# A change to a kernel

A Trainium2 kernel in Tile. Each change is traced through the code before it is run; then its result is given, and at the end why.

## The inputs

From the reference program:

~~~python
D_MODEL = 2048
BATCH = 1
SEQ = 512
DEPTH = 2
DIFF_HEADS = 8
DIFF_QK_DIM = 64
DIFF_V_DIM = 128
DIFF_WIDTH = DIFF_HEADS * DIFF_V_DIM
MLA_HEADS = 8
MLA_Q_RANK = 512
MLA_KV_RANK = 512
MLA_NOPE_DIM = 128
MLA_ROPE_DIM = 64
MLA_V_DIM = 128
MLA_WIDTH = MLA_HEADS * MLA_V_DIM
MIX_WIDTH = DIFF_WIDTH + MLA_WIDTH
IN_SIZES = (
    DIFF_HEADS * 2 * DIFF_QK_DIM,
    DIFF_HEADS * 2 * DIFF_QK_DIM,
    DIFF_WIDTH,
    DIFF_WIDTH,
    MLA_Q_RANK,
    MLA_KV_RANK,
    MLA_ROPE_DIM,
    MLA_WIDTH,
)
IN_WIDTH = sum(IN_SIZES)
ROPE_THETA = 10000.0
NUM_BUCKETS = 32
MAX_DISTANCE = 128
BLOCK_Q = 128
EPS = 1e-6
NEG_INF = -1e30
kernel_name = "hymba_diffattn_mla_hybrid"
_drawn_inputs = setup_inputs
def setup_inputs(seed: int = 0) -> dict:
    key = jax.random.key(seed)
    ks = jax.random.split(key, 12)
    f32 = jnp.float32
    x = jax.random.normal(ks[0], (BATCH, SEQ, D_MODEL), f32)
    norm_g = 1.0 + 0.02 * jax.random.normal(ks[1], (DEPTH, D_MODEL), f32)
    w_in = jax.random.normal(ks[2], (DEPTH, D_MODEL, IN_WIDTH), f32) * D_MODEL ** -0.5
    diff_lambda = 0.1 * jax.random.normal(ks[3], (DEPTH, 4, DIFF_QK_DIM), f32)
    diff_subln_g = 1.0 + 0.02 * jax.random.normal(ks[4], (DEPTH, DIFF_V_DIM), f32)
    rel_bias_table = 0.2 * jax.random.normal(ks[5], (NUM_BUCKETS, DIFF_HEADS), f32)
    mla_q_norm_g = 1.0 + 0.02 * jax.random.normal(ks[6], (DEPTH, MLA_Q_RANK), f32)
    w_uq = jax.random.normal(ks[7], (DEPTH, MLA_Q_RANK, MLA_HEADS * (MLA_NOPE_DIM + MLA_ROPE_DIM)), f32) * MLA_Q_RANK ** -0.5
    mla_kv_norm_g = 1.0 + 0.02 * jax.random.normal(ks[8], (DEPTH, MLA_KV_RANK), f32)
    w_ukv = jax.random.normal(ks[9], (DEPTH, MLA_KV_RANK, MLA_HEADS * (MLA_NOPE_DIM + MLA_V_DIM)), f32) * MLA_KV_RANK ** -0.5
    w_out = jax.random.normal(ks[10], (DEPTH, MIX_WIDTH, D_MODEL), f32) * MIX_WIDTH ** -0.5
    final_norm_g = 1.0 + 0.02 * jax.random.normal(ks[11], (D_MODEL,), f32)
    return {"x": x, "norm_g": norm_g, "w_in": w_in, "diff_lambda": diff_lambda,
            "diff_subln_g": diff_subln_g, "rel_bias_table": rel_bias_table,
            "mla_q_norm_g": mla_q_norm_g, "w_uq": w_uq, "mla_kv_norm_g": mla_kv_norm_g,
            "w_ukv": w_ukv, "w_out": w_out, "final_norm_g": final_norm_g}
def setup_inputs(seed=0):
    import zlib
    import numpy as np
    out = dict(_drawn_inputs(seed))
    spreads = {}
    factors = {'norm_g': 3.019,
     'diff_lambda': 3.331,
     'diff_subln_g': 6.796,
     'mla_q_norm_g': 8.0,
     'mla_kv_norm_g': 8.0,
     'final_norm_g': 2.905}
    for name, (base, spread) in spreads.items():
        noise = np.random.default_rng([zlib.crc32(name.encode()), seed]).standard_normal(out[name].shape)
        drawn = base * np.exp(spread * noise) if base else spread * noise
        out[name] = __import__('jax').numpy.asarray(drawn.astype(out[name].dtype))
    for name, factor in factors.items():
        out[name] = (out[name] * factor).astype(out[name].dtype)
    return out
~~~

## The kernel

This version passes the check below.

~~~python
import math
from contextlib import ExitStack
import concourse.bass as bass
import concourse.tile as tile
from concourse import mybir
from concourse.masks import make_identity
from concourse._compat import with_exitstack
F32 = mybir.dt.float32
F32R = mybir.dt.float32r
AF = mybir.ActivationFunctionType
ALU = mybir.AluOpType
AX = mybir.AxisListType
P = 128
T = 512
D = 2048
KC = D // P
DEPTH = 2
EW = 6208
C_Q, C_K, C_V, C_Z = 0, 1024, 2048, 3072
C_CQ, C_CKV, C_KR, C_ZB = 4096, 4608, 5120, 5184
EPS = 1e-6
NH = 8
MLA_SCALE = 192.0 ** -0.5
MLA_AT = {"S": (2.5, 3.5, 5.5, 7.5), "T": (5, 7, 9.5, 11), "A": (0.5, 1, 1.5, 2)}
DIFF_AT = {"S": (3, 4, 7, 10), "T": (6, 9, 13, 15), "A": (0.5, 1, 1.5, 2), "F": 5}
LAST_AT = {"S": (3, 4, 7, 10), "T": (6, 9, 13, 15), "A": (16.5, 17, 17.5, 18), "F": 20}
MIX_AT = 6
def after(at, n):
    return {k: tuple(v + n for v in vs) if k == "A" else vs + n if k == "F" else vs for k, vs in at.items()}
class WStream:
    def __init__(self, nc, pool, dma_ahead=2, split_ahead=1):
        self.nc, self.pool = nc, pool
        self.descs, self.raw, self.parts = [], {}, {}
        self.nd = self.ns = self.i = 0
        self.da, self.sa = dma_ahead, split_ahead
    def _dma(self, i):
        views, width, _ = self.descs[i]
        r = self.pool.tile([P, 1024], F32, tag="raw", name=f"raw{i}", bufs=2)
        for dst, src in views:
            self.nc.sync.dma_start(out=dst(r), in_=src)
        self.raw[i] = r
    def _split(self, i):
        nc = self.nc
        _, width, kind = self.descs[i]
        r = self.raw.pop(i)
        a = self.pool.tile([P, 1024], F32R, tag="whi", name=f"whi{i}", bufs=2)
        b = self.pool.tile([P, 1024], F32R, tag="wlo", name=f"wlo{i}", bufs=2)
        if kind == "kr":
            for t, k0 in ((a, 0), (b, 8)):
                tv = t.rearrange("p (k s c) -> p k s c", s=2, c=64)
                rv = r.rearrange("p (k c) -> p k c", c=64)[:, k0:k0 + 8, :]
                nc.scalar.copy(out=tv[:, :, 0, :], in_=rv)
                nc.vector.tensor_tensor(out=tv[:, :, 1, :], in0=rv, in1=tv[:, :, 0, :].bitcast(F32), op=ALU.subtract)
        else:
            nc.scalar.copy(out=a[:, :width], in_=r[:, :width])
            nc.vector.tensor_tensor(out=b[:, :width], in0=r[:, :width], in1=a[:, :width].bitcast(F32), op=ALU.subtract)
        self.parts[i] = (a, b)
    def ahead(self):
        while self.nd < min(self.i + self.da, len(self.descs)):
            self._dma(self.nd)
            self.nd += 1
        while self.ns < min(self.i + self.sa, len(self.descs)):
            self._split(self.ns)
            self.ns += 1
    def get(self, ahead=True):
        i = self.i
        self.i += 1
        if ahead:
            self.ahead()
        return self.parts.pop(i)
def run_jobs(ws, jobs, steps):
    steps = sorted(steps, key=lambda s: s[0])
    done = s = 0
    for n, gen in jobs:
        for _ in gen():
            done += 1
            n -= 1
            while s < len(steps) and steps[s][0] <= done:
                steps[s][1]()
                s += 1
        assert n == 0
    for _, f in steps[s:]:
        f()
@with_exitstack
def trunk(ctx, tc, x, norm_g, w_in, diff_lambda, diff_subln_g, rel_bias_table, mla_q_norm_g,
          w_uq, mla_kv_norm_g, w_ukv, w_out, final_norm_g, onehot, tables, out):
    nc = tc.nc
    x2 = x[0]
    out2 = out[0]
    sb = ctx.enter_context(tc.tile_pool(name="sb", bufs=1))
    psum = ctx.enter_context(tc.tile_pool(name="psum", bufs=1, space=bass.MemoryType.PSUM))
    dram = ctx.enter_context(tc.tile_pool(name="dram", bufs=1, space=bass.MemoryType.DRAM))
    ctx.enter_context(tc.manual_schedule(engines={mybir.EngineType.PE}))
    nc.scalar.preload_act_table_set("natural_log_exp_and_others")
    uid = [0]
    def t_(shape, dt, tag, bufs):
        uid[0] += 1
        return sb.tile(shape, dt, tag=tag, name=f"{tag}_{uid[0]}", bufs=bufs)
    def p_(tag, bufs):
        uid[0] += 1
        return psum.tile([P, T], F32, tag=tag, name=f"p{tag}_{uid[0]}", bufs=bufs)
    def tmp():
        return t_([P, T], F32, "tmp", 4)
    def f32(ap):
        return ap.bitcast(F32)
    ws = WStream(nc, sb)
    def b_half(src2d, c0, r0):
        def dst(r):
            return r.rearrange("p (k c) -> p k c", c=P)
        return ([(dst, src2d[r0:r0 + 1024, c0:c0 + P].rearrange("(k p) c -> p k c", p=P))], 1024, "std")
    def b_kouter(src2d, c0, j):
        def dst(r):
            return r.rearrange("p (k c) -> p k c", c=T)
        return ([(dst, src2d[j * 256:(j + 1) * 256, c0:c0 + T].rearrange("(k p) c -> p k c", p=P))], 1024, "std")
    def b_kr(src2d):
        def dst(r):
            return r.rearrange("p (k c) -> p k c", c=64)
        return ([(dst, src2d[:, C_KR:C_KR + 64].rearrange("(k p) c -> p k c", p=P))], 1024, "kr")
    def uq_view(src2d, c0, n):
        return src2d[:, c0:c0 + n].rearrange("(k p) c -> p k c", p=P)
    def b_uq(src2d, j):
        def part(o, n):
            return lambda r: r.rearrange("p (k c) -> p k c", c=256)[:, :, o:o + n]
        return ([(part(0, 192), uq_view(src2d, j * 384, 192)), (part(192, 64), uq_view(src2d, j * 384 + 320, 64))], 1024, "std")
    def b_uk(kv2d, h, uq2d=None):
        def dst(o):
            return lambda r: r[:, o:o + 512].rearrange("p (k c) -> p k c", c=P)
        views = [(dst(0), uq_view(kv2d, h * 256, P))]
        if uq2d is not None:
            views.append((dst(512), uq_view(uq2d, h * 192, P)))
        return (views, 512 * len(views), "std")
    def b_uv(src2d, q, j):
        views = []
        for k in range(2):
            def dst(r, k=k):
                return r[:, k * T:(k + 1) * T].rearrange("p (h c) -> p h c", c=P)
            row = (2 * j + k) * P
            views.append((dst, src2d[row:row + P, q * 1024:(q + 1) * 1024].rearrange("p (h c) -> p h c", c=256)[:, :, P:]))
        return (views, 1024, "std")
    ident = sb.tile([P, P], F32, name="ident")
    make_identity(nc, ident)
    ones = sb.tile([P, P], F32R, name="ones")
    ones_f = sb.tile([P, P], F32, name="ones_f")
    nc.vector.memset(ones_f, 1.0)
    nc.vector.tensor_copy(out=ones, in_=ones_f)
    eps = sb.tile([P, 1], F32, name="eps")
    nc.vector.memset(eps, EPS)
    NG = 32 + 16 + 8 + 8 + 2
    graw = t_([NG, P], F32, "graw", 1)
    nc.sync.dma_start(out=graw[0:32, :], in_=norm_g.rearrange("l (k p) -> (l k) p", p=P))
    nc.sync.dma_start(out=graw[32:48, :], in_=final_norm_g.rearrange("(k p) -> k p", p=P))
    nc.sync.dma_start(out=graw[48:56, :], in_=mla_q_norm_g.rearrange("l (k p) -> (l k) p", p=P))
    nc.sync.dma_start(out=graw[56:64, :], in_=mla_kv_norm_g.rearrange("l (k p) -> (l k) p", p=P))
    nc.sync.dma_start(out=graw[64:66, :], in_=diff_subln_g)
    xt = [None] * KC
    def fetch_x(k):
        xt[k] = t_([P, 4, P], F32, "mb", 8)
        nc.scalar.dma_start(out=xt[k], in_=x2[:, k * P:(k + 1) * P].rearrange("(t p) c -> p t c", p=P))
    for k in range(8):
        fetch_x(k)
    gps = p_("acc", 3)
    nc.tensor.transpose(out=gps[:, :NG], in_=graw, identity=ident[:NG, :NG])
    g = sb.tile([P, NG], F32, name="g")
    nc.vector.tensor_copy(out=g, in_=gps[:, :NG])
    def g_norm(l, k):
        return g[:, l * 16 + k:l * 16 + k + 1]
    def g_fin(k):
        return g[:, 32 + k:33 + k]
    def g_q(l, k):
        return g[:, 48 + l * 4 + k:49 + l * 4 + k]
    def g_kv(l, k):
        return g[:, 56 + l * 4 + k:57 + l * 4 + k]
    lam_init = [0.8 - 0.6 * math.exp(-0.3 * l) for l in range(DEPTH)]
    gsub = sb.tile([P, 2], F32, name="gsub")
    for l in range(DEPTH):
        nc.vector.tensor_scalar(out=gsub[:, l:l + 1], in0=g[:, 64 + l:65 + l], scalar1=1.0 - lam_init[l], scalar2=None, op0=ALU.mult)
    xres = dram.tile([DEPTH, KC, P, T], F32, name="xres")
    xh, xl = [None] * KC, [None] * KC
    def split_into(k, src, scale):
        hi = t_([P, T], F32R, f"xh{k}", 1)
        lo = t_([P, T], F32R, f"xl{k}", 1)
        if scale is None:
            nc.scalar.copy(out=hi, in_=src)
            nc.vector.tensor_tensor(out=lo, in0=src, in1=f32(hi), op=ALU.subtract)
        else:
            nc.scalar.activation(out=hi, in_=src, func=AF.Copy, scale=scale)
            nc.vector.scalar_tensor_tensor(out=lo, in0=src, scalar=scale, in1=f32(hi), op0=ALU.mult, op1=ALU.subtract)
        return hi, lo
    def load_x(k):
        ps = p_("tp", 2)
        for t in range(4):
            nc.tensor.transpose(out=ps[:, t * P:(t + 1) * P], in_=xt[k][:, t, :], identity=ident)
        if k + 8 < KC:
            fetch_x(k + 8)
        xr = t_([P, T], F32, "ma", 8)
        nc.vector.tensor_copy(out=xr, in_=ps)
        nc.gpsimd.dma_start(out=xres[0, k], in_=xr)
        xh[k], xl[k] = split_into(k, xr, g_norm(0, k))
        square_into(xr, k, KC - 1)
    def rsqrt_of(dst, src, n):
        shape = list(dst.shape)
        u, v = (tmp(), tmp()) if shape == [P, T] else [t_(shape, F32, f"rs{i}", 1) for i in range(2)]
        nc.scalar.activation(out=u, in_=src, func=AF.Identity, scale=1.0 / n, bias=eps[:, 0:1])
        nc.scalar.activation(out=dst, in_=u, func=AF.Ln)
        nc.scalar.activation(out=dst, in_=dst, func=AF.Exp, scale=-0.5)
        nc.scalar.activation(out=v, in_=dst, func=AF.Square)
        nc.vector.scalar_tensor_tensor(out=v, in0=u, scalar=-0.5, in1=v, op0=ALU.mult, op1=ALU.mult)
        nc.vector.scalar_tensor_tensor(out=dst, in0=v, scalar=1.5, in1=dst, op0=ALU.add, op1=ALU.mult)
    st = {}
    def square_into(src, i, last):
        sq = tmp() if i else t_([P, T], F32, "gate", 1)
        nc.scalar.activation(out=sq, in_=src, func=AF.Square)
        if i == 0:
            st["sq"] = sq
        else:
            nc.vector.tensor_tensor(out=st["sq"], in0=st["sq"], in1=sq, op=ALU.add)
        if i == last:
            st["sum"] = ones_sum(st["sq"])
    def ones_sum(acc):
        hi = t_([P, T], F32R, "kr", 2)
        lo = t_([P, T], F32R, "kr", 2)
        nc.scalar.copy(out=hi, in_=acc)
        nc.vector.tensor_tensor(out=lo, in0=acc, in1=f32(hi), op=ALU.subtract)
        def mm():
            ps = p_("acc", 3)
            nc.tensor.matmul(ps, ones, hi, start=True, stop=False)
            nc.tensor.matmul(ps, ones, lo, start=False, stop=True)
            return ps
        return mm
    def mm3(acc, wh, wl, rh, rl, first, last):
        nc.tensor.matmul(acc, wh, rh, start=first, stop=False)
        nc.tensor.matmul(acc, wh, rl, start=False, stop=False)
        nc.tensor.matmul(acc, wl, rh, start=False, stop=last)
    def job_proj(src2d, c0, evac, halves=(0, 1)):
        ws.descs += [b_half(src2d, c0, half * 1024) for half in halves]
        def gen():
            acc = p_("acc", 3)
            for i, half in enumerate(halves):
                hi, lo = ws.get()
                for k in range(8):
                    kc = half * 8 + k
                    c = slice(k * P, (k + 1) * P)
                    end = i == 1 and k == 7
                    mm3(acc, hi[:, c], lo[:, c], xh[kc], xl[kc], i == 0 and k == 0, end)
                    if end:
                        evac(acc)
                    if k % 2:
                        yield
        return 8, gen
    def job_kouter(src2d, c0, evac, xload):
        ws.descs += [b_kouter(src2d, c0, j) for j in range(8)]
        def gen():
            accs = [p_("acc", 3), p_("acc", 3), p_("s", 2), p_("s", 2)]
            xload(0)
            xload(1)
            for j in range(8):
                hi, lo = ws.get()
                for kk in range(2):
                    kc = 2 * j + kk
                    if kc + 2 < KC:
                        xload(kc + 2)
                    for i in range(4):
                        c = slice(kk * T + i * P, kk * T + (i + 1) * P)
                        mm3(accs[i], hi[:, c], lo[:, c], xh[kc], xl[kc], kc == 0, kc == KC - 1)
                        if kc == KC - 1:
                            evac(i)(accs[i])
                    yield
        return 16, gen
    def job_kr(src2d, evac):
        ws.descs.append(b_kr(src2d))
        def gen():
            acc = p_("acc", 3)
            ab = ws.get()
            for kc in range(KC):
                w = ab[kc // 8][:, (kc % 8) * P:(kc % 8 + 1) * P]
                nc.tensor.matmul(acc, w, xh[kc], start=kc == 0, stop=False)
                nc.tensor.matmul(acc, w, xl[kc], start=False, stop=kc == KC - 1)
                if kc == KC - 1:
                    evac(acc)
                if kc % 4 == 3:
                    yield
        return 4, gen
    def job_uq(src2d, j, cin):
        ws.descs.append(b_uq(src2d, j))
        def gen():
            hi, lo = ws.get()
            for o, evac in ((P, evac_qr), (0, evac_qn)):
                acc = p_("acc", 3)
                for kc in range(4):
                    c = cin[kc]
                    w = slice(kc * 256 + o, kc * 256 + o + P)
                    mm3(acc, hi[:, w], lo[:, w], c[:, 0, :], c[:, 1, :], kc == 0, kc == 3)
                    if kc == 3:
                        evac(acc)
                    if kc % 2:
                        yield
        return 4, gen
    def job_uk(kv2d, h, ckv, uq2d=None, cq=None):
        ws.descs.append(b_uk(kv2d, h, uq2d))
        def gen():
            hi, lo = ws.get()
            for o, evac, cin in ((0, evac_kn, ckv), (512, evac_qn, cq))[:1 if uq2d is None else 2]:
                acc = p_("acc", 3)
                for kc in range(4):
                    c = cin[kc]
                    w = slice(o + kc * P, o + (kc + 1) * P)
                    mm3(acc, hi[:, w], lo[:, w], c[:, 0, :], c[:, 1, :], kc == 0, kc == 3)
                    if kc == 3:
                        evac(acc)
                    if kc % 2:
                        yield
        return 2 if uq2d is None else 4, gen
    def job_v(blocks, parts, scaled_by):
        ws.descs += blocks
        n = 2 * len(blocks)
        def gen():
            accs = [p_("acc", 3), p_("acc", 3), p_("acc", 3), p_("o", 1)]
            v = t_([P, 2, 4 * T], F32R, "v", 1)
            for j in range(len(blocks)):
                hi, lo = ws.get()
                for kk in range(2):
                    kc = 2 * j + kk
                    xhi, xlo = parts(kc)
                    w = slice(kk * T, (kk + 1) * T)
                    for t in range(4):
                        c = slice(t * P, (t + 1) * P)
                        nc.tensor.matmul(accs[t], xhi[:, c], hi[:, w], start=kc == 0, stop=False)
                        nc.tensor.matmul(accs[t], xhi[:, c], lo[:, w], start=False, stop=False)
                        nc.tensor.matmul(accs[t], xlo[:, c], hi[:, w], start=False, stop=kc == n - 1)
                        if kc == n - 1:
                            vh, vl = v[:, 0, t * T:(t + 1) * T], v[:, 1, t * T:(t + 1) * T]
                            if scaled_by is None:
                                nc.scalar.copy(out=vh, in_=accs[t])
                                nc.vector.tensor_tensor(out=vl, in0=accs[t], in1=f32(vh), op=ALU.subtract)
                            else:
                                r = rstd[1][:, t:t + 1]
                                nc.scalar.activation(out=vh, in_=accs[t], func=AF.Copy, scale=r)
                                nc.vector.scalar_tensor_tensor(out=vl, in0=accs[t], scalar=r, in1=f32(vh), op0=ALU.mult, op1=ALU.subtract)
                        if t % 2:
                            yield
            st["v"] = v
        return 2 * n, gen
    def job_out_half(l, d, accs, ms):
        ws.descs.append(b_half(w_out[l], d * P, 1024))
        def gen():
            accs[d] = p_("acc", 3)
            hi, lo = ws.get()
            for k in range(8):
                c = slice(k * P, (k + 1) * P)
                mm3(accs[d], hi[:, c], lo[:, c], *ms[k], k == 0, False)
                if k % 2:
                    yield
        return 4, gen
    def job_out_rest(l, d, accs, ms, evac):
        ws.descs.append(b_half(w_out[l], d * P, 0))
        def gen():
            hi, lo = ws.get()
            for k in range(8):
                c = slice(k * P, (k + 1) * P)
                mm3(accs[d], hi[:, c], lo[:, c], *ms[8 + k], False, k == 7)
                if k == 7:
                    evac(accs[d])
                if k % 2:
                    yield
        return 4, gen
    def job_out_pair(l, accs, ms, evac):
        ws.descs += [b_half(w_out[l], d * P, 0) for d in range(2)]
        def gen():
            ws_ = [ws.get(), None]
            for d in range(2):
                if d:
                    ws_[1] = ws.get(False)
                for k in range(7):
                    c = slice(k * P, (k + 1) * P)
                    mm3(accs[d], ws_[d][0][:, c], ws_[d][1][:, c], *ms[8 + k], False, False)
                    if k % 2 or k == 6:
                        yield
            for d in range(2):
                c = slice(7 * P, 8 * P)
                mm3(accs[d], ws_[d][0][:, c], ws_[d][1][:, c], *ms[15], False, True)
                evac(d)(accs[d])
            ws.ahead()
            yield
        return 9, gen
    rstd = [None, None]
    def scaled(acc, dst):
        nc.vector.tensor_tensor(out=dst, in0=acc, in1=rstd[0], op=ALU.mult)
    def split2(dst, src):
        nc.scalar.copy(out=dst[:, 0, :], in_=src)
        nc.vector.tensor_tensor(out=dst[:, 1, :], in0=src, in1=f32(dst[:, 0, :]), op=ALU.subtract)
    def evac_c(lst):
        def f(acc):
            ct = t_([P, T], F32, "ma", 8)
            scaled(acc, ct)
            i = len(lst)
            lst.append(ct)
            square_into(ct, i, 3)
        return f
    def finish_c(lst, dst, gfun):
        def f():
            ps = st["sum"]()
            rc = tmp()
            rsqrt_of(rc, ps, 512)
            for i in range(4):
                cn = tmp()
                nc.vector.scalar_tensor_tensor(out=cn, in0=lst[i], scalar=gfun(i), in1=rc, op0=ALU.mult, op1=ALU.mult)
                c = t_([P, 2, T], F32R, "mb", 8)
                split2(c, cn)
                dst.append(c)
        return f
    def rope_shift(src, n):
        rot = tmp()
        for b in range(0, n, 64):
            nc.scalar.activation(out=rot[b:b + 32, :], in_=src[b + 32:b + 64, :], func=AF.Copy, scale=-1.0)
            nc.scalar.copy(out=rot[b + 32:b + 64, :], in_=src[b:b + 32, :])
        return rot
    def rope(src, n):
        rot = rope_shift(src, n)
        a = tmp()
        nc.vector.tensor_tensor(out=a[:n], in0=src[:n], in1=st["cos"][:n], op=ALU.mult)
        nc.vector.tensor_tensor(out=rot[:n], in0=rot[:n], in1=st["sin"][:n], op=ALU.mult)
        nc.vector.tensor_tensor(out=a[:n], in0=a[:n], in1=rot[:n], op=ALU.add)
        return a
    def evac_kr(acc):
        b = tmp()
        nc.scalar.copy(out=b[0:64, :], in_=acc[64:128, :])
        k = tmp()
        nc.vector.tensor_tensor(out=k[0:64, :], in0=acc[0:64, :], in1=b[0:64, :], op=ALU.add)
        nc.vector.tensor_tensor(out=k[0:64, :], in0=k[0:64, :], in1=rstd[0][0:64, :], op=ALU.mult)
        r = rope(k, 64)
        ka = t_([P, T], F32R, "kr", 2)
        kb = t_([P, T], F32R, "kr", 2)
        nc.scalar.copy(out=kb[0:64, :], in_=r[0:64, :])
        nc.scalar.copy(out=ka[64:128, :], in_=r[0:64, :])
        nc.vector.tensor_tensor(out=ka[0:64, :], in0=r[0:64, :], in1=f32(kb[0:64, :]), op=ALU.subtract)
        nc.vector.tensor_tensor(out=kb[64:128, :], in0=r[0:64, :], in1=f32(kb[0:64, :]), op=ALU.subtract)
        st["kr"] = (ka, kb)
    def evac_qr(acc):
        r = rope(acc, P)
        qa = t_([P, T], F32R, "sb", 2)
        qb = t_([P, T], F32R, "sb", 2)
        nc.scalar.copy(out=qa[0:64, :], in_=r[0:64, :])
        nc.scalar.copy(out=qb[64:128, :], in_=r[64:128, :])
        nc.vector.tensor_tensor(out=qa[64:128, :], in0=r[0:64, :], in1=f32(qa[0:64, :]), op=ALU.subtract)
        nc.vector.tensor_tensor(out=qb[0:64, :], in0=r[64:128, :], in1=f32(qb[64:128, :]), op=ALU.subtract)
        st["qr"] = (qa, qb)
    def evac_qn(acc):
        q = t_([P, 2, T], F32R, "qa", 1)
        split2(q, acc)
        st["q"] = q
    def evac_kn(acc):
        k = t_([P, 3, T], F32R, "ka", 1)
        split2(k, acc)
        st["k"] = k
    st["gates"] = []
    def evac_z(acc):
        z, e, r = tmp(), tmp(), tmp()
        scaled(acc, z)
        nc.vector.tensor_scalar(out=e, in0=z, scalar1=-87.0, scalar2=None, op0=ALU.max)
        nc.scalar.activation(out=e, in_=e, func=AF.Exp, scale=-1.0)
        nc.scalar.activation(out=r, in_=e, func=AF.Ln, bias=ones_f[:, 0:1])
        nc.scalar.activation(out=r, in_=r, func=AF.Exp, scale=-1.0)
        nc.vector.scalar_tensor_tensor(out=e, in0=e, scalar=1.0, in1=r, op0=ALU.add, op1=ALU.mult)
        nc.vector.scalar_tensor_tensor(out=e, in0=e, scalar=2.0, in1=r, op0=ALU.subtract, op1=ALU.mult)
        gate = t_([P, T], F32, "gate", 1)
        nc.vector.scalar_tensor_tensor(out=gate, in0=z, scalar=-1.0, in1=e, op0=ALU.mult, op1=ALU.mult)
        st["gates"].append(gate)
    def evac_dq(acc):
        q = tmp()
        scaled(acc, q)
        s = t_([P, 2, T], F32R, "qa", 1)
        nc.scalar.copy(out=s[0:64, 0, :], in_=q[0:64, :])
        nc.scalar.copy(out=s[64:128, 1, :], in_=q[64:128, :])
        nc.vector.tensor_tensor(out=s[64:128, 0, :], in0=q[0:64, :], in1=f32(s[0:64, 0, :]), op=ALU.subtract)
        nc.vector.tensor_tensor(out=s[0:64, 1, :], in0=q[64:128, :], in1=f32(s[64:128, 1, :]), op=ALU.subtract)
        st["q"] = s
    def evac_dk(acc):
        k = tmp()
        scaled(acc, k)
        s = t_([P, 3, T], F32R, "ka", 1)
        nc.scalar.copy(out=s[:, 2, :], in_=k)
        nc.scalar.copy(out=s[64:128, 0, :], in_=k[0:64, :])
        nc.scalar.copy(out=s[0:64, 1, :], in_=k[64:128, :])
        nc.vector.tensor_tensor(out=s[0:64, 0, :], in0=k[0:64, :], in1=f32(s[0:64, 2, :]), op=ALU.subtract)
        nc.vector.tensor_tensor(out=s[64:128, 1, :], in0=k[64:128, :], in1=f32(s[64:128, 2, :]), op=ALU.subtract)
        st["k"] = s
    PTW = 13 * P
    def softmax(ps, n, bias, scale, tag):
        s = t_([P, T], F32, tag, 2)
        m = t_([P, 2], F32, "m", 8)
        nc.vector.tensor_tensor_reduce(out=s[:, :n], in0=ps[:, :n], in1=bias, scale=-scale, scalar=3.0e38,
                                       op0=ALU.add, op1=ALU.min, accum_out=m[:, 0:1])
        nc.scalar.activation(out=s[:, :n], in_=s[:, :n], func=AF.Exp, scale=-1.0, bias=m[:, 0:1], accum_out=m[:, 1:2])
        nc.vector.reciprocal(out=m[:, 1:2], in_=m[:, 1:2])
        return s, m
    def transpose_w(h, qb, w):
        ps = p_("tp", 2)
        for kb in range(qb + 1):
            nc.tensor.transpose(out=ps[:, kb * P:(kb + 1) * P], in_=w[:, kb * P:(kb + 1) * P], identity=ident)
        n = (qb + 1) * P
        def view(t):
            return t.rearrange("p (b c) -> p b c", c=P)[:, qb:4 * qb + 1:3, :]
        pv = ps[:, :n].rearrange("p (b c) -> p b c", c=P)
        nc.scalar.copy(out=view(h["ph"]), in_=pv)
        nc.vector.tensor_tensor(out=view(h["pl"]), in0=pv, in1=f32(view(h["ph"])), op=ALU.subtract)
    def av(h, kb):
        if kb == 0:
            h["o"] = p_("o", 1)
        o = h["o"][:, kb * P:]
        r = slice(kb * 512, kb * 512 + 512 - kb * P)
        v = slice(kb * T + h["e"] * P, kb * T + (h["e"] + 1) * P)
        vh, vl = h["v"][:, 0, v], h["v"][:, 1, v]
        nc.tensor.matmul(o, vh, h["ph"][:, r], start=kb == 0, stop=False)
        nc.tensor.matmul(o, vh, h["pl"][:, r], start=False, stop=False)
        nc.tensor.matmul(o, vl, h["ph"][:, r], start=False, stop=kb == 3)
    def new_pt(h):
        h["ph"] = t_([P, PTW], F32R, "pth", 1)
        h["pl"] = t_([P, PTW], F32R, "ptl", 1)
    def schedule(at, s_step, t_step, av_step):
        return [(at[n][i], f(i)) for n, f in (("S", s_step), ("T", t_step), ("A", av_step)) for i in range(4)]
    def mla_steps(hd, done, at):
        parity = hd % 2
        h = {"e": hd % 4}
        def s_step(qb):
            def f():
                if qb == 0:
                    h.update(q=st["q"], k=st["k"], qr=st["qr"][parity])
                n = (qb + 1) * P
                c = slice(qb * P, (qb + 1) * P)
                ps = p_("s", 2)
                q, k, qr, (ka, kb) = h["q"], h["k"], h["qr"], st["kr"]
                mm3(ps[:, :n], q[:, 0, c], q[:, 1, c], k[:, 0, :n], k[:, 1, :n], True, False)
                if parity == 0:
                    nc.tensor.matmul(ps[:, :n], qr[:, c], ka[:, :n], start=False, stop=False)
                    nc.tensor.matmul(ps[:, :n], qr[0:64, c], kb[0:64, :n], start=False, stop=True)
                else:
                    nc.tensor.matmul(ps[:, :n], qr[:, c], kb[:, :n], start=False, stop=False)
                    nc.tensor.matmul(ps[:, :n], qr[64:128, c], ka[64:128, :n], start=False, stop=True)
                s, m = softmax(ps, n, st["mask"][:, 384 - qb * P:], MLA_SCALE, "sa")
                nc.scalar.activation(out=s[:, :n], in_=s[:, :n], func=AF.Copy, scale=m[:, 1:2])
                h[qb] = s
            return f
        def t_step(qb):
            def f():
                if qb == 0:
                    new_pt(h)
                transpose_w(h, qb, h.pop(qb))
            return f
        def av_step(kb):
            def f():
                if kb == 0:
                    h["v"] = st["v"]
                av(h, kb)
                if kb == 3:
                    m = t_([P, T], F32, "ma", 8)
                    nc.vector.tensor_tensor(out=m, in0=h["o"], in1=st["gates"].pop(0), op=ALU.mult)
                    done(m)
            return f
        return schedule(at, s_step, t_step, av_step)
    def diff_steps(l, hd, done, at):
        h = {"e": hd % 4}
        def s_step(qb):
            def f():
                if qb == 0:
                    h.update(q=st["q"], k=st["k"], b=st["bias"][hd])
                n = (qb + 1) * P
                c = slice(qb * P, (qb + 1) * P)
                p0, p1 = p_("s", 2), p_("s", 2)
                q, k = h["q"], h["k"]
                nc.tensor.matmul(p0[:, :n], q[:, 0, c], k[:, 0, :n], start=True, stop=False)
                nc.tensor.matmul(p1[:, :n], q[:, 1, c], k[:, 1, :n], start=True, stop=False)
                nc.tensor.matmul(p0[:, :n], q[0:64, 0, c], k[0:64, 2, :n], start=False, stop=True)
                nc.tensor.matmul(p1[:, :n], q[64:128, 1, c], k[64:128, 2, :n], start=False, stop=True)
                bias = h["b"][:, 384 - qb * P:]
                s0, m0 = softmax(p0, n, bias, 0.125, "sa")
                s1, m1 = softmax(p1, n, bias, 0.125, "sb")
                nc.scalar.activation(out=s0[:, :n], in_=s0[:, :n], func=AF.Copy, scale=m0[:, 1:2])
                nc.vector.tensor_tensor(out=m1[:, 1:2], in0=m1[:, 1:2], in1=nlam[:, l:l + 1], op=ALU.mult)
                nc.vector.scalar_tensor_tensor(out=s1[:, :n], in0=s1[:, :n], scalar=m1[:, 1:2], in1=s0[:, :n], op0=ALU.mult, op1=ALU.add)
                h[qb] = s1
            return f
        def t_step(qb):
            def f():
                if qb == 0:
                    new_pt(h)
                transpose_w(h, qb, h.pop(qb))
            return f
        def av_step(kb):
            def f():
                if kb == 0:
                    h["v"] = st["v"]
                av(h, kb)
                if kb == 3:
                    sq = tmp()
                    nc.scalar.activation(out=sq, in_=h["o"], func=AF.Square)
                    h["sum"] = ones_sum(sq)
            return f
        def fin():
            ps = h["sum"]()
            r = tmp()
            rsqrt_of(r, ps, 128)
            nc.vector.scalar_tensor_tensor(out=r, in0=h["o"], scalar=gsub[:, l:l + 1], in1=r, op0=ALU.mult, op1=ALU.mult)
            nc.vector.tensor_tensor(out=r, in0=r, in1=st["gates"].pop(0), op=ALU.mult)
            m = t_([P, 2, T], F32R, "mb", 8)
            split2(m, r)
            done(m)
        return schedule(at, s_step, t_step, av_step) + [(at["F"], fin)]
    nlam = sb.tile([P, 2], F32, name="nlam")
    brow = dram.tile([NH, P, 640], F32, name="brow")
    st["bias"] = {}
    def small_setup():
        lp = tmp()
        nc.gpsimd.dma_start(out=lp, in_=bass.AP(tensor=diff_lambda.tensor, offset=diff_lambda.offset, ap=[[0, P], [1, 512]]))
        lv = lp.rearrange("p (l a b c) -> p l a b c", l=2, a=2, b=2)
        pr = tmp()
        prv = pr[:, :256].rearrange("p (l a c) -> p l a c", l=2, a=2)
        for l in range(2):
            nc.vector.tensor_tensor(out=prv[:, l], in0=lv[:, l, :, 0, :], in1=lv[:, l, :, 1, :], op=ALU.mult)
        es = sb.tile([P, 4], F32, name="es")
        nc.vector.reduce_sum(out=es, in_=pr[:, :256].rearrange("p (a c) -> p a c", c=64), axis=AX.X)
        nc.scalar.activation(out=es, in_=es, func=AF.Exp)
        for l in range(2):
            nc.vector.tensor_tensor(out=nlam[:, l:l + 1], in0=es[:, 2 * l + 1:2 * l + 2], in1=es[:, 2 * l:2 * l + 1], op=ALU.subtract)
            nc.vector.tensor_scalar(out=nlam[:, l:l + 1], in0=nlam[:, l:l + 1], scalar1=-lam_init[l], scalar2=None, op0=ALU.add)
        tab = sb.tile([33, NH], F32, name="tab")
        nc.gpsimd.dma_start(out=tab[0:32, :], in_=rel_bias_table)
        nc.vector.tensor_scalar(out=tab[0:32, :], in0=tab[0:32, :], scalar1=8.0, scalar2=None, op0=ALU.mult)
        nc.vector.memset(tab[32:33, :], -8.0e30)
        oh = t_([33, 640], F32, "ptl", 1)
        nc.gpsimd.dma_start(out=oh, in_=onehot)
        tv = t_([NH, 640], F32, "pth", 1)
        for o, n in ((0, 512), (512, 128)):
            ps = p_("acc", 3)
            nc.tensor.matmul(ps[:NH, :n], tab, oh[:, o:o + n], start=True, stop=True)
            nc.vector.tensor_copy(out=tv[:, o:o + n], in_=ps[:NH, :n])
        nc.gpsimd.dma_start(out=brow, in_=bass.AP(tensor=tv.tensor, offset=tv.offset, ap=[list(tv.ap[0]), [0, P], [1, 640]]))
    def load_bias(hd):
        b = t_([P, T], F32, "cs", 3)
        v = brow[hd]
        nc.gpsimd.dma_start(out=b, in_=bass.AP(tensor=v.tensor, offset=v.offset + 127, ap=[[639, P], [1, T]]))
        st["bias"][hd] = b
    def load_tables():
        for i, n in enumerate(("cos", "sin", "mask")):
            st[n] = t_([P, T], F32, "cs", 3)
            nc.gpsimd.dma_start(out=st[n], in_=tables[i])
    def stats_x():
        ps = st["sum"]()
        r = t_([P, T], F32, "rstd", 1)
        rsqrt_of(r, ps, D)
        rstd[0] = r
        r4 = t_([P, 4], F32, "rstd4", 1)
        rsqrt_of(r4, token_sums(), D)
        rstd[1] = r4
    def token_sums():
        ps = p_("acc", 3)
        for t in range(4):
            nc.tensor.matmul(ps[:, t:t + 1], st["sq"][:, t * P:(t + 1) * P], ones_f[:, 0:1], start=t == 0, stop=t == 3)
        return ps[:, 0:4]
    all_jobs, all_steps = [], []
    def add(jobs, *steps):
        start = sum(n for n, _ in all_jobs)
        all_jobs.extend(jobs)
        all_steps.extend((start + at, f) for group in steps for at, f in group)
    ms = {}
    xnew = {}
    yt = {}
    for l in range(DEPTH):
        wi = w_in[l]
        last = l == DEPTH - 1
        cq, ckv, cqn, ckvn = [], [], [], []
        ecq, eckv = evac_c(cq), evac_c(ckv)
        def z_job(c0, wi=wi):
            return job_proj(wi, c0, evac_z)
        if l == 0:
            add([job_kouter(wi, C_CQ, lambda i, e=ecq: e, load_x)], [(14, stats_x)])
        else:
            add([job_proj(wi, C_CQ + i * P, ecq, (1, 0)) for i in range(4)], [(4.5, stats_x)])
        add([job_proj(wi, C_CKV + i * P, eckv) for i in range(4)],
            [(0.5, load_tables), (4, finish_c(cq, cqn, lambda i, l=l: g_q(l, i)))],
            [(16, small_setup)] if l == 0 else [])
        add([job_kr(wi, evac_kr)], [(2, finish_c(ckv, ckvn, lambda i, l=l: g_kv(l, i)))])
        mix = [None] * 16
        mslot = {}
        def keep(i, mix=mix, mslot=mslot):
            def f(m):
                mix[i] = m
                if i < 8:
                    mslot[8 + i] = (m[:, 0, :], m[:, 1, :])
            return f
        def kq_jobs(h, l=l, cqn=cqn, ckvn=ckvn):
            if h % 2:
                return [job_uk(w_ukv[l], h, ckvn, w_uq[l], cqn)]
            return [job_uq(w_uq[l], h // 2, cqn), job_uk(w_ukv[l], h, ckvn)]
        def v_mla(q, l=l, ckvn=ckvn):
            return job_v([b_uv(w_ukv[l], q, j) for j in range(2)], lambda kc: (ckvn[kc][:, 0, :], ckvn[kc][:, 1, :]), None)
        def v_diff(q, wi=wi):
            return job_v([b_kouter(wi, C_V + q * T, j) for j in range(8)], lambda kc: (xh[kc], xl[kc]), True)
        def d_jobs(h, wi=wi):
            return [job_proj(wi, C_Q + h * P, evac_dq), job_proj(wi, C_K + h * P, evac_dk)]
        add(kq_jobs(0))
        for h in range(NH):
            jobs = [z_job(C_ZB + h * P)] + ([v_mla(h // 4)] if h % 4 == 0 else [])
            jobs += kq_jobs(h + 1) if h < NH - 1 else d_jobs(0)
            add(jobs, mla_steps(h, keep(8 + h), after(MLA_AT, sum(n for n, _ in jobs))))
        accs = {}
        def split_mix(mix=mix, ms=mslot):
            for i in range(8):
                ms[i] = split_into(i, mix[8 + i], None)
        def out_evac(d, l=l, last=last):
            def f(acc):
                r = st["res"].pop(d)
                xn = t_([P, T], F32, "ma", 8) if d < 8 or last else tmp()
                nc.vector.tensor_tensor(out=xn, in0=acc, in1=r, op=ALU.add)
                if not last:
                    nc.gpsimd.dma_start(out=xres[l + 1, d], in_=xn)
                square_into(xn, d, -1 if last else KC - 1)
                if last:
                    nc.scalar.activation(out=xn, in_=xn, func=AF.Copy, scale=g_fin(d))
                elif d >= 8:
                    xh[d], xl[d] = split_into(d, xn, g_norm(l + 1, d))
                xnew[d] = xn
            return f
        def load_res(d, l=l):
            def f():
                r = t_([P, T], F32, "cs", 3)
                nc.gpsimd.dma_start(out=r, in_=xres[l, d])
                st.setdefault("res", {})[d] = r
            return f
        for h in range(NH):
            bias = [(0, lambda h=h: [load_bias(i) for i in ((0, 1) if h == 0 else (h + 1,)) if i < NH])]
            jobs = [z_job(C_Z + h * P)]
            if h < NH - 1:
                jobs += ([v_diff(h // 4)] if h % 4 == 0 else []) + d_jobs(h + 1)
                add(jobs, bias, diff_steps(l, h, keep(h), after(DIFF_AT, sum(n for n, _ in jobs))))
            else:
                jobs += [job_out_half(l, 0, accs, mslot), job_out_half(l, 1, accs, mslot), job_out_pair(l, accs, mslot, out_evac)]
                add(jobs, [(0, load_res(0)), (0, load_res(1)), (MIX_AT, split_mix), (22, load_res(2))],
                    diff_steps(l, h, keep(h), LAST_AT))
        def tail_steps(d):
            def f():
                ps = p_("tp", 2)
                for t in range(4):
                    nc.tensor.transpose(out=ps[:, t * P:(t + 1) * P], in_=xnew[d][:, t * P:(t + 1) * P], identity=ident)
                q, o = divmod(d, 4)
                for t in range(4):
                    if o == 0:
                        i = 4 * q + t
                        yt[t, q] = t_([P, T], F32, f"x{'hl'[i // 8]}{8 + i % 8}", 1)
                    eng = nc.scalar.copy if t % 2 else nc.vector.tensor_copy
                    eng(out=yt[t, q][:, o * P:(o + 1) * P], in_=ps[:, t * P:(t + 1) * P])
            return f
        def next_split(l=l):
            for k in range(8):
                xh[k], xl[k] = split_into(k, xnew[k], g_norm(l + 1, k))
        for d in range(2, KC):
            pre = [(1, load_res(d + 1))] if d + 1 < KC else []
            post = [(2, tail_steps(d - 1))] if last else []
            if last and d == 2:
                post = [(1, tail_steps(0)), (3, tail_steps(1))]
            add([job_out_half(l, d, accs, mslot), job_out_rest(l, d, accs, mslot, out_evac(d))], pre, post)
        if not last:
            add([], [(0, next_split)])
        else:
            add([], [(0, tail_steps(KC - 1))])
    def finish():
        r = sb.tile([P, 4], F32, name="rfin")
        rsqrt_of(r, token_sums(), D)
        for q in range(4):
            for t in range(4):
                y = yt[t, q]
                if t % 2:
                    nc.scalar.activation(out=y, in_=y, func=AF.Copy, scale=r[:, t:t + 1])
                else:
                    nc.vector.tensor_scalar(out=y, in0=y, scalar1=r[:, t:t + 1], scalar2=None, op0=ALU.mult)
                nc.sync.dma_start(out=out2[t * P:(t + 1) * P, q * T:(q + 1) * T], in_=y)
    ws.ahead()
    run_jobs(ws, all_jobs, all_steps)
    finish()
_INS = ['x', 'norm_g', 'w_in', 'diff_lambda', 'diff_subln_g', 'rel_bias_table', 'mla_q_norm_g',
        'w_uq', 'mla_kv_norm_g', 'w_ukv', 'w_out', 'final_norm_g']
_OUTS = [((1, 512, 2048), 'float32')]
def _shape_constants():
    import numpy as np
    f = np.float32
    dist = 511 - np.arange(640)
    n = np.maximum(dist, 0)
    nf = np.maximum(n, 1).astype(f)
    large = 16 + (np.log(nf / f(16)) / f(math.log(128 / 16)) * f(16)).astype(np.int32)
    bucket = np.where(n < 16, n, np.minimum(large, 31))
    onehot = np.zeros((33, 640), f)
    onehot[bucket, np.arange(640)] = 1.0
    onehot[:32, dist < 0] = 0.0
    onehot[32, dist < 0] = 1.0
    inv = f(1.0) / (f(10000.0) ** (np.arange(0, 64, 2, dtype=f) / f(64)))
    ang = np.arange(T, dtype=f)[:, None] * inv[None, :].astype(f)
    ang = np.concatenate([ang, ang, ang, ang], axis=1).T
    mask = np.where(np.arange(T)[None, :] - 384 > np.arange(P)[:, None], f(-1e30), f(0))
    return onehot, np.stack([np.cos(ang), np.sin(ang), mask]).astype(f)
def kernel(**inputs):
    import numpy as _np
    import concourse.bacc as _bacc
    import concourse.tile as _tile
    from concourse import mybir as _mybir
    from concourse.bass_utils import run_bass_kernel_spmd as _run
    nc = _bacc.Bacc("TRN2", target_bir_lowering=False, num_devices=1)
    arrays, args = {}, []
    onehot, tables = _shape_constants()
    given = [(n, inputs[n]) for n in _INS] + [("onehot", onehot), ("tables", tables)]
    for name, a in given:
        a = _np.ascontiguousarray(a)
        arrays[f"in_{name}_dram"] = a
        args.append(nc.dram_tensor(f"in_{name}_dram", a.shape, _mybir.dt.from_np(a.dtype), kind="ExternalInput").ap())
    for i, (shape, dtype) in enumerate(_OUTS):
        dt = _mybir.dt.from_np(_np.dtype(dtype))
        args.append(nc.dram_tensor(f"out_{i}_dram", shape, dt, kind="ExternalOutput").ap())
    with _tile.TileContext(nc) as tc:
        trunk(tc, *args)
    r = _run(nc, [arrays], core_ids=[0])
    got = tuple(r.results[0][f"out_{i}_dram"] for i in range(len(_OUTS)))
    return got[0]
~~~

## The check

Each version is built for the chip and then run in the instruction-level simulator with its race detector on. The run must end, and the outputs must be finite and agree with the reference within bounds. A version can fail by a data race, a semaphore race, a deadlock, NaN or inf, wrong values, a read of memory that it has not written, or a refusal by the build. The simulator fills memory that was never written with NaN and refuses most reads of bytes that still belong to an earlier tile. Tile gives a tile its slot at its first write; tiles of one tag take their slots in the order in which the code first writes them, while other ready work may be reordered; a deadlock over slots is found when the kernel is built. The race detector takes semaphore waits and drains, with what follows from them, as order. Queue order serves between TensorE's matmuls and transposes, except in the row-tile case below; on another engine it does not order a compute instruction's write after an earlier compute instruction's read, whatever the distance. It also counts as data races, when nothing orders them, two engines on one PSUM bank and 32-partition quadrant, reads included; two matmuls from different row tiles of one tiling mode into one bank and quadrant; and two Pool instructions in which different Q7 cores both read or both write the same 16 partitions, the cores being counted from each operand's start partition. A wait on an engine's compute instruction covers its earlier compute instructions. Most reads of SBUF or PSUM bytes last written under another tensor's name are refused, padding included.

## Change 1, to the kernel above

~~~diff
--- before.py
+++ after.py
@@ -22,9 +22,10 @@
 NH = 8
 MLA_SCALE = 192.0 ** -0.5
 MLA_AT = {"S": (2.5, 3.5, 5.5, 7.5), "T": (5, 7, 9.5, 11), "A": (0.5, 1, 1.5, 2)}
+FIRST_AT = {"S": (2.5, 3.5, 5.5, 7.5), "T": (5, 7, 9.5, 11), "A": (0.5, 1, 1.5, 2)}
 DIFF_AT = {"S": (3, 4, 7, 10), "T": (6, 9, 13, 15), "A": (0.5, 1, 1.5, 2), "F": 5}
 LAST_AT = {"S": (3, 4, 7, 10), "T": (6, 9, 13, 15), "A": (16.5, 17, 17.5, 18), "F": 20}
-MIX_AT = 6
+MIX_AT = 4
 def after(at, n):
     return {k: tuple(v + n for v in vs) if k == "A" else vs + n if k == "F" else vs for k, vs in at.items()}
 class WStream:
@@ -90,7 +91,7 @@
     sb = ctx.enter_context(tc.tile_pool(name="sb", bufs=1))
     psum = ctx.enter_context(tc.tile_pool(name="psum", bufs=1, space=bass.MemoryType.PSUM))
     dram = ctx.enter_context(tc.tile_pool(name="dram", bufs=1, space=bass.MemoryType.DRAM))
-    ctx.enter_context(tc.manual_schedule(engines={mybir.EngineType.PE}))
+    ctx.enter_context(tc.manual_schedule(engines={mybir.EngineType.PE, mybir.EngineType.SP, mybir.EngineType.Pool}))
     nc.scalar.preload_act_table_set("natural_log_exp_and_others")
     uid = [0]
     def t_(shape, dt, tag, bufs):
@@ -145,35 +146,47 @@
     nc.vector.tensor_copy(out=ones, in_=ones_f)
     eps = sb.tile([P, 1], F32, name="eps")
     nc.vector.memset(eps, EPS)
-    NG = 32 + 16 + 8 + 8 + 2
-    graw = t_([NG, P], F32, "graw", 1)
-    nc.sync.dma_start(out=graw[0:32, :], in_=norm_g.rearrange("l (k p) -> (l k) p", p=P))
-    nc.sync.dma_start(out=graw[32:48, :], in_=final_norm_g.rearrange("(k p) -> k p", p=P))
-    nc.sync.dma_start(out=graw[48:56, :], in_=mla_q_norm_g.rearrange("l (k p) -> (l k) p", p=P))
-    nc.sync.dma_start(out=graw[56:64, :], in_=mla_kv_norm_g.rearrange("l (k p) -> (l k) p", p=P))
-    nc.sync.dma_start(out=graw[64:66, :], in_=diff_subln_g)
     xt = [None] * KC
     def fetch_x(k):
         xt[k] = t_([P, 4, P], F32, "mb", 8)
         nc.scalar.dma_start(out=xt[k], in_=x2[:, k * P:(k + 1) * P].rearrange("(t p) c -> p t c", p=P))
-    for k in range(8):
+    fetch_x(0)
+    gvecs = {}
+    def fetch_g(key, vecs, eng):
+        n = sum(v.shape[0] for v in vecs)
+        raw = t_([n, P], F32, "graw", 1)
+        o = 0
+        for v in vecs:
+            eng.dma_start(out=raw[o:o + v.shape[0], :], in_=v)
+            o += v.shape[0]
+        gvecs[key] = raw
+    def turn_g(key):
+        raw = gvecs[key]
+        n = raw.shape[0]
+        ps = p_("acc", 3)
+        nc.tensor.transpose(out=ps[:, :n], in_=raw, identity=ident[:n, :n])
+        gvecs[key] = sb.tile([P, n], F32, name=f"g{key}")
+        nc.vector.tensor_copy(out=gvecs[key], in_=ps[:, :n])
+    def g_norm(l, k):
+        return gvecs["n"][:, l * 16 + k:l * 16 + k + 1]
+    def g_fin(k):
+        return gvecs["r"][:, k:k + 1]
+    def g_q(l, k):
+        return gvecs["r"][:, 16 + l * 4 + k:17 + l * 4 + k]
+    def g_kv(l, k):
+        return gvecs["r"][:, 24 + l * 4 + k:25 + l * 4 + k]
+    fetch_g("n", [norm_g.rearrange("l (k p) -> (l k) p", p=P)], nc.scalar)
+    for k in range(1, 8):
         fetch_x(k)
-    gps = p_("acc", 3)
-    nc.tensor.transpose(out=gps[:, :NG], in_=graw, identity=ident[:NG, :NG])
-    g = sb.tile([P, NG], F32, name="g")
-    nc.vector.tensor_copy(out=g, in_=gps[:, :NG])
-    def g_norm(l, k):
-        return g[:, l * 16 + k:l * 16 + k + 1]
-    def g_fin(k):
-        return g[:, 32 + k:33 + k]
-    def g_q(l, k):
-        return g[:, 48 + l * 4 + k:49 + l * 4 + k]
-    def g_kv(l, k):
-        return g[:, 56 + l * 4 + k:57 + l * 4 + k]
     lam_init = [0.8 - 0.6 * math.exp(-0.3 * l) for l in range(DEPTH)]
     gsub = sb.tile([P, 2], F32, name="gsub")
-    for l in range(DEPTH):
-        nc.vector.tensor_scalar(out=gsub[:, l:l + 1], in0=g[:, 64 + l:65 + l], scalar1=1.0 - lam_init[l], scalar2=None, op0=ALU.mult)
+    def rest_of_g():
+        fetch_g("r", [final_norm_g.rearrange("(k p) -> k p", p=P), mla_q_norm_g.rearrange("l (k p) -> (l k) p", p=P),
+                      mla_kv_norm_g.rearrange("l (k p) -> (l k) p", p=P), diff_subln_g], nc.gpsimd)
+    def turn_rest():
+        turn_g("r")
+        for l in range(DEPTH):
+            nc.vector.tensor_scalar(out=gsub[:, l:l + 1], in0=gvecs["r"][:, 32 + l:33 + l], scalar1=1.0 - lam_init[l], scalar2=None, op0=ALU.mult)
     xres = dram.tile([DEPTH, KC, P, T], F32, name="xres")
     xh, xl = [None] * KC, [None] * KC
     def split_into(k, src, scale):
@@ -190,6 +203,8 @@
         ps = p_("tp", 2)
         for t in range(4):
             nc.tensor.transpose(out=ps[:, t * P:(t + 1) * P], in_=xt[k][:, t, :], identity=ident)
+        if k == 0:
+            turn_g("n")
         if k + 8 < KC:
             fetch_x(k + 8)
         xr = t_([P, T], F32, "ma", 8)
@@ -247,10 +262,10 @@
                     if k % 2:
                         yield
         return 8, gen
-    def job_kouter(src2d, c0, evac, xload):
+    def job_kouter(src2d, c0, accs, xload):
         ws.descs += [b_kouter(src2d, c0, j) for j in range(8)]
         def gen():
-            accs = [p_("acc", 3), p_("acc", 3), p_("s", 2), p_("s", 2)]
+            accs.extend([p_("acc", 3), p_("acc", 3), p_("s", 2), p_("s", 2)])
             xload(0)
             xload(1)
             for j in range(8):
@@ -262,8 +277,6 @@
                     for i in range(4):
                         c = slice(kk * T + i * P, kk * T + (i + 1) * P)
                         mm3(accs[i], hi[:, c], lo[:, c], xh[kc], xl[kc], kc == 0, kc == KC - 1)
-                        if kc == KC - 1:
-                            evac(i)(accs[i])
                     yield
         return 16, gen
     def job_kr(src2d, evac):
@@ -672,13 +685,15 @@
         def z_job(c0, wi=wi):
             return job_proj(wi, c0, evac_z)
         if l == 0:
-            add([job_kouter(wi, C_CQ, lambda i, e=ecq: e, load_x)], [(14, stats_x)])
+            acc4 = []
+            add([job_kouter(wi, C_CQ, acc4, load_x)],
+                [(2, rest_of_g), (13, turn_rest), (17.5, stats_x), (18, lambda e=ecq, aa=acc4: [e(a) for a in aa])])
         else:
             add([job_proj(wi, C_CQ + i * P, ecq, (1, 0)) for i in range(4)], [(4.5, stats_x)])
         add([job_proj(wi, C_CKV + i * P, eckv) for i in range(4)],
-            [(0.5, load_tables), (4, finish_c(cq, cqn, lambda i, l=l: g_q(l, i)))],
+            [(0.5, load_tables), (9 if l == 0 else 4, finish_c(cq, cqn, lambda i, l=l: g_q(l, i)))],
             [(16, small_setup)] if l == 0 else [])
-        add([job_kr(wi, evac_kr)], [(2, finish_c(ckv, ckvn, lambda i, l=l: g_kv(l, i)))])
+        add([job_kr(wi, evac_kr), z_job(C_ZB)], [(2, finish_c(ckv, ckvn, lambda i, l=l: g_kv(l, i)))])
         mix = [None] * 16
         mslot = {}
         def keep(i, mix=mix, mslot=mslot):
@@ -690,7 +705,7 @@
         def kq_jobs(h, l=l, cqn=cqn, ckvn=ckvn):
             if h % 2:
                 return [job_uk(w_ukv[l], h, ckvn, w_uq[l], cqn)]
-            return [job_uq(w_uq[l], h // 2, cqn), job_uk(w_ukv[l], h, ckvn)]
+            return [job_uk(w_ukv[l], h, ckvn), job_uq(w_uq[l], h // 2, cqn)]
         def v_mla(q, l=l, ckvn=ckvn):
             return job_v([b_uv(w_ukv[l], q, j) for j in range(2)], lambda kc: (ckvn[kc][:, 0, :], ckvn[kc][:, 1, :]), None)
         def v_diff(q, wi=wi):
@@ -699,13 +714,14 @@
             return [job_proj(wi, C_Q + h * P, evac_dq), job_proj(wi, C_K + h * P, evac_dk)]
         add(kq_jobs(0))
         for h in range(NH):
-            jobs = [z_job(C_ZB + h * P)] + ([v_mla(h // 4)] if h % 4 == 0 else [])
+            jobs = ([z_job(C_ZB + h * P)] if h else []) + ([v_mla(h // 4)] if h % 4 == 0 else [])
             jobs += kq_jobs(h + 1) if h < NH - 1 else d_jobs(0)
-            add(jobs, mla_steps(h, keep(8 + h), after(MLA_AT, sum(n for n, _ in jobs))))
+            add(jobs, mla_steps(h, keep(8 + h), after(MLA_AT if h else FIRST_AT, sum(n for n, _ in jobs))))
         accs = {}
-        def split_mix(mix=mix, ms=mslot):
-            for i in range(8):
+        def split_mix(i, mix=mix, ms=mslot):
+            def f():
                 ms[i] = split_into(i, mix[8 + i], None)
+            return f
         def out_evac(d, l=l, last=last):
             def f(acc):
                 r = st["res"].pop(d)
@@ -734,7 +750,7 @@
                 add(jobs, bias, diff_steps(l, h, keep(h), after(DIFF_AT, sum(n for n, _ in jobs))))
             else:
                 jobs += [job_out_half(l, 0, accs, mslot), job_out_half(l, 1, accs, mslot), job_out_pair(l, accs, mslot, out_evac)]
-                add(jobs, [(0, load_res(0)), (0, load_res(1)), (MIX_AT, split_mix), (22, load_res(2))],
+                add(jobs, [(0, load_res(0)), (0, load_res(1)), (22, load_res(2))] + [(MIX_AT + 0.75 * i, split_mix(i)) for i in range(8)],
                     diff_steps(l, h, keep(h), LAST_AT))
         def tail_steps(d):
             def f():
~~~

### Trace

1. Hunks in order.
   - Constants: `FIRST_AT` added (equal to `MLA_AT`), `MIX_AT` 6 to 4.
   - `manual_schedule` gains SP and Pool.
   - Gain vectors: one `graw` [66,128] becomes two, [32,128] and [34,128], with tiles `gn` and `gr`; `turn_g` takes an `acc` PSUM tile.
   - `load_x(0)` calls `turn_g("n")`.
   - `job_kouter`: the evacuation leaves the loop; `accs` is a list from outside.
   - Layer 0 steps: `rest_of_g` at 2, `turn_rest` at 13, `stats_x` 14 to 17.5, evacuation at 18, `finish_c(cq)` 4 to 9.
   - Head 0's gate job moves beside `job_kr`; even heads emit `job_uk` before `job_uq`.
   - `split_mix` becomes eight steps, 0.75 apart.

2. Gain layout. `raw` "r" holds rows 16 + 8 + 8 + 2 = 34: final 0–15, q 16–23, kv 24–31, subln 32–33. `g_fin` reads k, `g_q` 16+4l+k, `g_kv` 24+4l+k, `gsub` 32+l. All match, and every row of each `raw` is written by a DMA before the transpose. The slot of `graw` (bufs 1) passes from "n" to "r" at done 2, while `turn_g("n")` sits in `load_x(0)`, before the first yield. `g_norm(0, 0)` is read by `split_into` further down in the same `load_x(0)`, after `gvecs["n"]` is written.

3. Does Pool or SP in code order block itself? Pool carries the `xres` stores, the gain loads of "r", tables, setup, bias and residual loads. A fixed order is harmless if each slot's old holder is last used earlier in code. For `cs` (bufs 3): res0 takes bias 5's slot, res1 bias 6's, res2 (at 22) bias 7's, whose last S step is at 10. SP carries `raw` loads, each two splits behind. Nothing there closes a cycle by itself.

4. The `acc` tag in layer 0, bufs 3. First writes in code order:
   - `turn_g("n")` takes one slot, given back by its `tensor_copy`.
   - `accs.extend([p_("acc", 3), p_("acc", 3), p_("s", 2), p_("s", 2)])`: the first matmuls take two `acc` slots, a0 and a1. They stay live until they are evacuated.
   - `turn_rest`, after done 13, takes the third slot and gives it back after its copy.
   PSUM has 8 banks, all used: acc 3, tp 2, s 2, o 1. No fourth `acc` slot exists.

5. Counting yields by hand. `job_kouter` yields 16 times, so done = 16 when it ends. `run_jobs` fires a step only if `steps[s][0] <= done`, so 17.5 does not fire at 16. The next generator, CKV job 0, starts: `acc = p_("acc", 3)`, then `mm3` for k = 0 with `start` true, then k = 1, then a yield: done = 17. Is 17.5 <= 17? No. Then k = 2, 3 and a yield: done = 18. Now `stats_x` fires, followed by the evacuation at 18.

6. Who holds `acc` at that point? a0 and a1 still wait for the evacuation, and CKV job 0's accumulator got the third slot at its first matmul. All three are taken. `stats_x` begins with `ps = st["sum"]()`, whose `mm` does `ps = p_("acc", 3)` and a matmul into it: a fourth tile.

7. Can one of the three be freed without that matmul?
   - a0 and a1 are read by `e(a)`, that is `evac_c`, which calls `scaled(acc, ct)` with `in1=rstd[0]`. `rstd[0]` is the tile `r` that `rsqrt_of(r, ps, D)` writes from this very `ps`. So their release waits on the sum matmul.
   - CKV job 0's accumulator is closed by its k = 7 of half 1, at done 24, later on the PE; its `evac_c` needs `rstd[0]` too.
   - PE is in `manual_schedule`, so the sum matmul may not be moved ahead of CKV job 0, nor CKV job 0's remaining matmuls ahead of it. Tiles of one tag are also first written in code order.
   The sum matmul waits for a slot that only its own result can free. This is a cycle.

8. Might the old timing have had the same count? Formerly `stats_x` ran at 14, with only a0 and a1 live, so the sum and then `token_sums` used the third slot in turn. `rstd` was known before the in-loop evacuation at kc 15. Moving the step past 16 lets CKV job 0 in first, and that is the whole difference.

9. Remaining places, briefly.
   - `split_mix`: fired at done 4, 5, 6, 7, 7, 8, 9, 10. Half 0 of the gate job reads `xh[0..7]` by done 4, so the slots are releasable. `ms[6]` (done 9) is read on the way to done 12, like `ms[7]` (done 10); `job_out_half` reaches k = 6 only after done 11.
   - Moved head 0 gate: the `gate` slot's earlier holder, `st["sq"]` of CKV, was last read by `ones_sum` when CKV ended. The next gate evacuates at done 8 of head 1, after head 0's last A step.
   - Swapped `job_uk`/`job_uq`: `ka` and `qa` are rewritten only after the previous head's last S step (done 8), as S runs no later than 7.5.
   - `kr` tag: cq's hi/lo are read by `finish_c(cq)` at done 25, long before CKV's `ones_sum` at done 48.

10. Weighing. One fault, certain on every schedule: four `acc` tiles live against three slots, with the release dependent on the fourth. Such a slot deadlock is found while the kernel is built, before any value is computed. The forecast is a deadlock at `stats_x` in layer 0.

Verdict before the run: it deadlocks (chance of passing: 3 in 100).

### Result

The version deadlocked.

~~~text
DeadlockException: Deadlock detected!
Tile whi10_713 (needed by I-715, InstTensorCopy from kernel.py::56) is waiting for a slot of tag 'whi' of pool 'sb' (bufs=2); all of that tag's slots are held by whi8_597, whi9_628.
Tile pacc_111_650 (needed by I-651, InstMatmult from kernel.py::241) is waiting for a slot of tag 'acc' of pool 'psum' (bufs=3); all of that tag's slots are held by pacc_107_625, pacc_10_107, pacc_11_108.
Tile raw12_746 (needed by I-747, InstDMACopy from kernel.py::41) is waiting for a slot of tag 'raw' of pool 'sb' (bufs=2); all of that tag's slots are held by raw10_626, raw11_711.
If the tiles on a line above must be live at the same time, raise bufs= for their tag or give some of them another tag.
  line 832, in kernel: with _tile.TileContext(nc) as tc:
~~~

## Trying a fix

Steps 5 to 7 found it: the waiting `pacc_111_650` is the sum tile of `stats_x`; holders `pacc_10_107` and `pacc_11_108` are a0 and a1, `pacc_107_625` is CKV job 0's. The `whi10_713` and `raw12_746` lines follow. The sum must precede CKV job 0's slot.

~~~diff
--- before.py
+++ after.py
@@ -688,5 +688,5 @@
             acc4 = []
             add([job_kouter(wi, C_CQ, acc4, load_x)],
-                [(2, rest_of_g), (13, turn_rest), (17.5, stats_x), (18, lambda e=ecq, aa=acc4: [e(a) for a in aa])])
+                [(2, rest_of_g), (13, turn_rest), (16, stats_x), (18, lambda e=ecq, aa=acc4: [e(a) for a in aa])])
         else:
             add([job_proj(wi, C_CQ + i * P, ecq, (1, 0)) for i in range(4)], [(4.5, stats_x)])
~~~

At done 16 `job_kouter` has ended and CKV job 0 has not started. The sum, `token_sums` and CKV job 0 take the third `acc` slot in turn, each freed without a0 or a1. The evacuation at 18 then has `rstd[0]` and releases both before CKV job 1 at 24. The remaining risk is a hidden second fault in the new SP and Pool order or the regrouped gains; their slot lifetimes count out cleanly. Chance of passing: 88 in 100.

The patched version passed the check.

The run confirms that the slot cycle is gone and shows no second fault; the patched version was not run on a chip. The patch cures the fault. It gives up the matmuls of CKV k = 0 to 3 ahead of the sum on PE; the evacuation at 18 stays. "The sum must precede CKV job 0's slot" is too strong: one held accumulator moved to the idle `p_("o", 1)` would also leave a slot.

## Why change 1 failed

The deciding rule is the check's: a tile gets its slot at its first write, and tiles of one tag are first written in code order. The manual PE order then keeps the projection's remaining matmuls behind the sum's. Before the change `stats_x` ran at 14, before the projection opened its accumulator, so the sum and `token_sums` could use the third slot in turn.

On a chip. The build stops while the instructions are being ordered, so no program exists and nothing reaches a chip.

The trace in hindsight. The forecast of a deadlock was right, and steps 5 to 7 decided it. Recounted and holding: 34 gain rows, eight PSUM banks, the `cs` rotation, and the eight `split_mix` firings at 4, 5, 6, 7, 7, 8, 9, 10. The trace did not foresee the `whi` and `raw` waits, which only follow. The patched version passed with every other hunk in place, which agrees with step 9 in the simulator, though no run tested those hunks alone.

To carry over. When a step whose result is needed to free accumulators is moved past the start of the next job under a manual PE order, count the tiles of that tag live when it fires, its own included, and check whether any can be freed without its result.
